# A change to a kernel

A Trainium2 kernel in Tile. Each change is traced through the code before it is run; then its result is given, and at the end why.

## The inputs

From the reference program:

~~~python
D_MODEL = 1024
BATCH = 1
SEQ = 512
DEPTH = 1
D_MIX = D_MODEL
D_PLE = 256
DA = D_MIX // 2
HA = 4
DA_V = DA // HA
DA_QK = DA_V // 2
DB = D_MIX - DA
HB = 16
DB_H = DB // HB
D_IN = 3 * DA + 3 * DB
GRID_W = 64
WIN_R = 8
WIN_C = 16
Q_COLS = 16
K_COLS = 32
ROPE_THETA = 10000.0
EPS = 1e-6
Q_BLOCK = 128
NEG = -1e30
N_GROUPS = 4
EXPERTS_PER_GROUP = 8
N_EXPERTS = N_GROUPS * EXPERTS_PER_GROUP
TOP_K = 2
D_EXPERT = 512
MOE_BLOCK = 128
DEPTH_2 = 2
CTX_LEN = 256
NORM_EPS = 1e-6
N_MIXERS = 2
GQA_HEADS = 16
GQA_KV_HEADS = 4
GQA_GROUP = GQA_HEADS // GQA_KV_HEADS
GQA_HEAD_DIM = 64
GQA_WIDTH = GQA_HEADS * GQA_HEAD_DIM
GQA_KV_WIDTH = GQA_KV_HEADS * GQA_HEAD_DIM
GQA_IN_COLS = 2 * GQA_KV_WIDTH + 2 * GQA_WIDTH
GQA_CTX_COLS = 2 * GQA_KV_WIDTH
MLA_HEADS = 16
MLA_NOPE = 64
MLA_ROPE = 32
MLA_V = 64
MLA_Q_LORA = 384
MLA_KV_LORA = 256
MLA_WIDTH = MLA_HEADS * MLA_V
MLA_CTX_COLS = MLA_KV_LORA + MLA_ROPE
MLA_IN_COLS = MLA_CTX_COLS + MLA_Q_LORA + MLA_WIDTH
def setup_inputs(seed=0):
    out = dict(first_inputs(seed))
    for name, value in second_inputs(seed + 1).items():
        if name != "x":
            out[name + "_2"] = value
    return out
def setup_inputs(seed=0):
    import zlib
    import numpy as np
    out = dict(_drawn_inputs(seed))
    spreads = {}
    factors = {'g_qa': 3.269,
     'g_ka': 3.58,
     'lam_k2': 8.0,
     'g_qb': 8.0,
     'g_kb': 8.0,
     'rpb': 2.919,
     'g_plg': 8.0,
     'g_ple': 6.802,
     'ctx_2': 7.205,
     'c_ctx_2': 2.834,
     'l0_b_mod_2': 8.0,
     'l0_norm_2': 8.0,
     'l0_q_norm_2': 8.0,
     'l0_k_norm_2': 8.0,
     'l1_b_mod_2': 8.0,
     'l1_norm_2': 8.0,
     'l1_kv_a_norm_2': 8.0,
     'l1_q_a_norm_2': 8.0,
     'l1_w_q_b_2': 4.831,
     'l1_q_norm_2': 8.0,
     'l1_k_nope_norm_2': 8.0,
     'l1_k_rope_norm_2': 8.0}
    for name, (base, spread) in spreads.items():
        noise = np.random.default_rng([zlib.crc32(name.encode()), seed]).standard_normal(out[name].shape)
        drawn = base * np.exp(spread * noise) if base else spread * noise
        out[name] = __import__('jax').numpy.asarray(drawn.astype(out[name].dtype))
    for name, factor in factors.items():
        out[name] = (out[name] * factor).astype(out[name].dtype)
    return out
~~~

## The kernel

This version passes the check below. Parts that the changes do not touch are left out, as marked.

~~~python
import math
from contextlib import ExitStack
from itertools import chain
import concourse.bass as bass
import concourse.tile as tile
from concourse import mybir
from concourse.bass import ds
from concourse.masks import make_identity
from concourse._compat import with_exitstack
F32 = mybir.dt.float32
F32R = mybir.dt.float32r
BF16 = mybir.dt.bfloat16
I32 = mybir.dt.int32
U32 = mybir.dt.uint32
AF = mybir.ActivationFunctionType
OP = mybir.AluOpType
AX = mybir.AxisListType
PSUM = bass.MemoryType.PSUM
DRAM = bass.MemoryType.DRAM
P = 128
S = 512
NC4 = S // P
D = 1024
L = 256
E = 32
FE = 512
SLOT = 64
NBLK = 48
EPS = 1e-6
NEG = -1e30
PADV = 4096.0
# ... lines 32 to 38 stand in the diff
    def __init__(self, tiles):
        self.t = tiles
    def hi(self, k, c):
        return self.t[c][0][:, k]
    def lo(self, k, c):
        return self.t[c][1][:, k]
class ByFeat:
    def __init__(self, tiles, per):
        self.t, self.per = tiles, per
    def hik(self, k):
        return self.t[k // self.per][:, 0, k % self.per]
    def lok(self, k):
        return self.t[k // self.per][:, 1, k % self.per]
    def hi(self, k, c):
        return self.hik(k)[:, c * P:(c + 1) * P]
    def lo(self, k, c):
        return self.lok(k)[:, c * P:(c + 1) * P]
@with_exitstack
def block_kernel(ctx: ExitStack, tc: tile.TileContext, I, out, dbg=None):
    nc = tc.nc
    dbg = dbg or (lambda name, ap: None)
    cst = ctx.enter_context(tc.tile_pool(name="cst", bufs=1))
    pool = {t: ctx.enter_context(tc.tile_pool(name=t, bufs=n)) for t, n in
            (("px", N_X), ("praw", N_RAW), ("pw", N_W), ("py", N_Y), ("pk", N_K), ("p2", N_2))}
    sm = ctx.enter_context(tc.tile_pool(name="sm", bufs=2))
    dr = ctx.enter_context(tc.tile_pool(name="dr", bufs=1, space=DRAM))
    psS = ctx.enter_context(tc.tile_pool(name="psS", bufs=2, space=PSUM))
    psT = ctx.enter_context(tc.tile_pool(name="psT", bufs=2, space=PSUM))
    psD = ctx.enter_context(tc.tile_pool(name="psD", bufs=2, space=PSUM))
    def allocator(p):
        def f(shape, dt=F32, name=p):
            return pool[p].tile(shape, dt, name=name, tag=p)
        return f
    XT, RAW, W, Y, K3, T2 = (allocator(p) for p in pool)
    def SM(shape, tag, dt=F32, bufs=2):
        return sm.tile(shape, dt, name=tag, tag=tag, bufs=bufs)
    def S2():
        return psS.tile([P, 2, 512], F32, name="s2", tag="s2")
    def T1(dt=F32):
        return psT.tile([P, 512], dt, name="t1", tag="t1")
    def D1(dt=F32):
        return psD.tile([P, 512], dt, name="d1", tag="d1")
    def TP(dt=F32):
        return (D1 if beside[0] else T1)(dt)
    beside = [False]
    def ap_of(src, offset, dims):
        return bass.AP(tensor=src.tensor, offset=src.offset + offset, ap=dims)
    def row_bc(src, n, offset=0):
        return ap_of(src, offset, [[0, P], [1, n]])
    def load(dst, src):
        nc.sync.dma_start(dst, src)
    store = load
    def rows(c):
        return slice(c * P, (c + 1) * P)
    def mm(o, l, r, start, stop):
        nc.tensor.matmul(o, l, r, start=start, stop=stop)
    def tr(o, x):
        nc.tensor.transpose(o, x, identr if x.dtype == F32R else ident)
    eng = {"act": nc.scalar, "dve": nc.vector, "pool": nc.gpsimd}
    held = dict.fromkeys(eng, 0.0)
    def busy(**us):
        for e, t in us.items():
            held[e] += t
        top = max(held.values()) - 4.0
        for e in held:
            held[e] = max(held[e], top)
    def share(**us):
        e = min(us, key=lambda e: held[e] + us[e])
        busy(**{e: us[e]})
        return eng[e]
    def kcols(ap):
        return math.prod(ap.shape[1:]) / 1000
    def copy(o, i):
        e = share(act=0.06 + 0.83 * kcols(o), dve=0.07 + 1.04 * kcols(o))
        (e.copy if e is nc.scalar else e.tensor_copy)(o, i)
    def sub_lo(lo, x, hi):
        nc.vector.tensor_tensor(lo, x, hi.bitcast(F32), op=OP.subtract)
    def split2(hi, lo, x):
        e = share(act=0.1 + 0.83 * kcols(hi), dve=0.07 + 0.8 * kcols(hi))
        (e.copy if e is nc.scalar else e.tensor_copy)(hi, x)
        e = share(dve=0.07 + 1.04 * kcols(hi), pool=0.1 + 2.3 * kcols(hi))
        e.tensor_tensor(lo, x, hi.bitcast(F32), op=OP.subtract)
    def rsq(ssq, n, inv_n):
        m, y, u = (SM([P, n], t, bufs=3) for t in ("rs_m", "rs_y", "rs_u"))
        nc.vector.tensor_scalar(m, ssq, inv_n, EPS, op0=OP.mult, op1=OP.add)
        if n <= 4:
            nc.gpsimd.tensor_tensor(y, m, mhalf.to_broadcast([P, n]), op=OP.pow)
            return y
        nc.vector.tensor_scalar(y.bitcast(I32), m.bitcast(I32), 1, None, op0=OP.logical_shift_right)
        nc.vector.tensor_scalar(y.bitcast(I32), y.bitcast(I32), -1, 0x5F3759DF, op0=OP.mult, op1=OP.add)
        for _ in range(3):
            nc.vector.scalar_tensor_tensor(u, m, -0.5, y, op0=OP.mult, op1=OP.mult)
            nc.vector.tensor_mul(u, u, y)
            nc.vector.scalar_tensor_tensor(y, u, 1.5, y, op0=OP.add, op1=OP.mult)
        return y
# ... lines 134 to 140 stand in the diff
            while 2 * len(self.raw) < self.nk and n != 0:
                k0 = 2 * len(self.raw)
                kn = min(2, self.nk - k0)
                t = RAW([P, kn, self.ncol], name="raw")
                o = 0
                for c0, m in self.ranges:
                    load(t[:, :, o:o + m], self.view[:, k0:k0 + kn, c0:c0 + m])
                    o += m
                self.raw.append(t)
                n = n and n - 1
            return self
# ... lines 152 to 163 stand in the diff
        def chunk(self, c):
# ... lines 165 to 171 stand in the diff
            self.evac(c, o)
    lo_flip, lo_mod = [0], [4]
    def run_blocks(ds_, done=None, nxt=()):
        for _ in blocks(ds_, done, nxt):
            pass
    def blocks(ds_, done=None, nxt=()):
        q = list(ds_) + list(nxt)
        q[0].load().split()
        for i, d in enumerate(ds_):
            n = q[i + 1] if i + 1 < len(q) else None
            for c in range(d.ntc):
                if n is not None and c == max(0, d.ntc - 2):
                    n.load().split()
                d.chunk(c)
                yield
            if done:
                done(i)
                yield
    def run_groups(make, step=None):
        for _ in group_steps(make):
            if step:
                step()
    def split_late(d, units):
        n = [0]
        def step():
            n[0] += 1
            if n[0] == units - 5:
                d.load()
            if n[0] > units - 4:
                d.split(1)
        return step
    def group_steps(make):
        late = []
        pos = [0, 0]
        def advance(lag):
            if len(late) - pos[0] > lag:
                late[pos[0]][0]()
                pos[0] += 1
            if pos[0] - pos[1] > 1:
                late[pos[1]][1]()
                pos[1] += 1
        cur = make[0]()
        for f in cur[0]:
            f()
        for i in range(len(make)):
            _, n, st, end, lag = cur
# ... lines 218 to 220 left out
            for c in range(n):
# ... lines 222 to 228 left out
                late.append((lambda st=st, c=c: st[1](c), values))
# ... lines 230 to 243 left out
    def prepared(make, others, *keep):
        for _ in range(keep[0]):
# ... lines 246 to 250 left out
        for _ in range(keep[1]):
            next(others, None)
        return lambda: ([], *rest)
    def ahead(prep):
        runs = []
        for f in prep:
            if f.__name__ == "stage":
                runs.append([[f], []])
            else:
                runs[-1][1].append(f)
# ... lines 261 to 267 left out
    def make_X(y, nk, dst=None):
        hi, lo = dst or (XT([P, nk, P], F32R, name=s) for s in ("Xhi", "Xlo"))
        for k0 in range(0, nk, 4):
# ... lines 271 to 275 left out
            nc.scalar.copy(hi[:, k0:k0 + kn], pv)
            sub_lo(lo[:, k0:k0 + kn], pv, hi[:, k0:k0 + kn])
        return hi, lo
    def make_Xs(ys, nk):
        per = 1024 // (nk * P)
        X = []
        for c, y in enumerate(ys):
            if c % per == 0:
                t = [Y([P, min(per, len(ys) - c), nk, P], F32R, name=s) for s in ("Xhi", "Xlo")]
            X.append(make_X(y, nk, [u[:, c % per] for u in t]))
# ... lines 286 to 292 left out
    def bcast_h(g, nh):
        return g[:, None, :].to_broadcast([P, nh, g.shape[-1]])
    def rope(y, A, Bt, q):
        nh, d = y.shape[1], y.shape[2]
# ... lines 297 to 326 left out
    def stack(dst, src, ntc, view=None):
        for c0 in range(0, ntc, 4):
            cn = min(4, ntc - c0)
            ps = TP(F32R)
            for c in range(cn):
                x = src(c0 + c)
                tr(ps[:x.shape[1], c * P:(c + 1) * P], x)
            ps = ps[:x.shape[1], :cn * P].bitcast(F32)
# ... lines 335 to 346 left out
    junk = cst.tile([P, D], BF16, name="junk")
# ... lines 348 to 350 left out
    xn_d = dr.tile([S, D], F32, name="xn_d")
    h_d = dr.tile([S, D], F32, name="h_d")
    h3_d = dr.tile([S, D], F32, name="h3_d")
    x1_d = dr.tile([S, D], F32, name="x1_d")
    sg_d = dr.tile([S, D], F32, name="sg_d")
    y_d = dr.tile([2 * S * 2, 512], F32, name="y_d")
    mod_d = [dr.tile([2, 3 * D], F32, name=f"mod{i}") for i in range(2)]
    kv0_d = dr.tile([2, L, 256], F32, name="kv0_d")
    kvc_d = dr.tile([2, L, D], F32, name="kvc_d")
    def attn_pair(ntc, nk, prep, scores, v, gate, OT, k_out, lag):
# ... lines 361 to 364 left out
        def A(c):
# ... lines 366 to 368 left out
            for h in range(2):
# ... lines 370 to 372 left out
                p = ((W, RAW if PR2 == "RAW" else W)[h] if nk > 512 else T2)([P, nk], name="pr")
                nc.scalar.activation(p, ps, AF.Exp, bias=st[:, h:h + 1],
                                     accum_out=sums[:, c, h:h + 1])
                pr.append(p)
# ... lines 377 to 379 left out
        def turn(c):
            pr = prs.pop(c)
            if c % g == 0:
                PT.append([(W if nk > 512 else T2)([P, 4, g * P], name="PT") for _ in range(2 * nkc // 4)])
# ... lines 384 to 388 left out
        def values(c):
            if not po:
                po.append(D1())
            if (c + 1) % g:
                return
            pt = PT.pop(0)
# ... lines 395 to 418 left out
    def split_stack(dst, parts, ntc, dup, alloc=None, outs=None, flip=False):
        alloc = alloc or (T2 if ntc <= 4 else K3)
        d = parts[0].shape[-1]
        r = P // d - (d == 32)
        tiles = []
        def stage():
            tiles.append(alloc([P, ntc, r, d], F32R, name="stg"))
            o = 0
            for p in parts:
                split_rows(tiles[0][:, o:o + p.shape[1]], p, "qk"[(dup == "k") != flip])
                o += p.shape[1]
        def turn(i):
            def f():
                s = outs[i] if outs else alloc([P, ntc * P], F32R, name="stk")
                t = tiles[0].rearrange("p c a d -> p c (a d)")
                n = 64 if i else r * d
                s = s[64:] if i and flip else s[:n]
                dst.append(s)
                stack(s, lambda c: t[:, c, :n] if flip else t[:, c, r * d - n:], ntc)
            return f
        return [stage] + [turn(i) for i in range(2 if dup == "k" and d == 64 else 1)]
    def split_rows(t, x, dup):
        def at(i):
            return t[:, :, i] if len(t.shape) == 4 else t[:, :, :, i]
        hi, lo = (0, 1) if dup == "q" else (1, 0)
        split2(at(hi), at(lo), x)
        if t.shape[-2] == 3:
            e = share(act=0.1 + 0.83 * kcols(x), dve=0.07 + 0.5 * kcols(x))
            (e.copy if e is nc.scalar else e.tensor_copy)(at(2), at(hi).bitcast(F32))
    def segments(nk):
        return [(0, nk)] if nk <= 512 else [(0, nk - 512), (nk - 512, 512)]
    def qk_scores(q, k, nk, kr=None, flip=False):
        def f(h, c, ps):
            for o, n in segments(nk):
                a = 64 if flip and h else 0
                ops = [(q[h][0], k[h][0]), (q[h][0][a:a + 64], k[h][1])]
                if kr is not None:
                    ops.append((q[h][1], kr))
                for i, (a, b) in enumerate(ops):
                    mm(ps[:, o:o + n], a[:, rows(c)], b[:, o:o + n], i == 0, i == len(ops) - 1)
        return f
    w0v = I["l0_w_in_2"].rearrange("(p c) n -> p c n", c=8)
    w1v = I["l1_w_in_2"].rearrange("(p c) n -> p c n", c=8)
    kvb_v = I["l1_w_kv_b_2"].rearrange("(p c) n -> p c n", c=2)
    qb_v = I["l1_w_q_b_2"].rearrange("(p c) n -> p c n", c=3)
    def mod_row(l, i, which):
        t = Y([P, D], name="mrow")
        load(t, row_bc(mod_d[l], D, (i * 3 + which) * D))
        return t
    def ada_X(x, A, Bs):
        r = row_norm(x, D)
        y = Y([P, D], name="ly")
# ... lines 471 to 473 left out
    def mod_layer(l, cv):
        wv = I[f"l{l}_w_mod_2"].rearrange("(p c) n -> p c n", c=8)
        bm = Y([P, 8, P], name="bm")
        nc.vector.memset(bm, 0.0)
        for i in range(2):
            load(bm[i::32], I[f"bm{l}"])
# ... lines 480 to 499 left out
    def heads4(lo, n, d):
        return lambda ps: ps[:, lo:lo + n].rearrange("p (h d) -> p h d", h=4)[:, :, :d]
# ... lines 502 to 533 left out
    def router(lg, res):
        V = nc.vector
        room = [None, 1024]
        def new(shape, dt=F32):
            n = math.prod(shape[1:])
# ... lines 539 to 544 left out
            if len(shape) == 3:
                t = t.rearrange("p (a b) -> p a b", a=shape[1])
            if len(shape) == 4:
                t = t.rearrange("p (a b c) -> p a b c", a=shape[1], b=shape[2])
# ... lines 549 to 566 left out
        def b3(ap, shape):
            return ap.unsqueeze(2).to_broadcast(shape)
        gl, el = lg[:, :, 0:4], lg[:, :, 4:36].rearrange("p c (g e) -> p c e g", g=4)
        gm, gsum, gate, vm = [new([P, NC4]) for _ in range(4)]
        gs, ge, gv, oh = [new([P, NC4, 4]) for _ in range(4)]
        V.tensor_reduce(gm, gl, op=OP.max, axis=AX.X)
        V.tensor_tensor(gs, gl, b3(gm, [P, NC4, 4]), op=OP.subtract)
# ... lines 574 to 595 left out
        V.tensor_tensor(e2, m8[:, :, 1], m8[:, :, 0], op=OP.subtract)
# ... lines 597 to 614 left out
        pos, qv, ovb, col, sl = [new([P, 8]) for _ in range(5)]
        V.tensor_tensor(t, OH, ps[:, 0, :256].rearrange("p (i e) -> p i e", i=8), op=OP.mult)
        V.tensor_reduce(pos, t, op=OP.add, axis=AX.X)
        cnt, nblk, inc, exc = [new([P, E]) for _ in range(4)]
# ... lines 619 to 623 left out
        V.tensor_tensor(exc, inc, nblk, op=OP.subtract)
# ... lines 625 to 631 left out
        V.scalar_tensor_tensor(ovb, ovb, 31.0, exf, op0=OP.add, op1=OP.subtract)
# ... lines 633 to 642 left out
        V.scalar_tensor_tensor(cpf, cpf, 64.0, sl, op0=OP.mult, op1=OP.add)
        OG, OS = new([P, 8, P]), new([P, 8, P])
        V.tensor_tensor(OG, i128[:, None, :].to_broadcast([P, 8, P]), b3(cpf, [P, 8, P]), op=OP.is_equal)
        V.tensor_tensor(OS, i64.rearrange("p a s -> p (a s)")[:, None, :].to_broadcast([P, 8, P]),
                        b3(sl, [P, 8, P]), op=OP.is_equal)
        CG, CS = new([P, 8, NBLK // 2]), new([P, 8, NBLK])
        for t_, w, cc, vv in ((CG, NBLK // 2, chf, vtok), (CS, NBLK, col, vrow)):
            V.tensor_tensor(t_, i128[:, None, :w].to_broadcast([P, 8, w]), b3(cc, [P, 8, w]), op=OP.is_equal)
            V.tensor_tensor(t_, t_, b3(vv.rearrange("p k c -> p (k c)"), [P, 8, w]), op=OP.mult)
        ps = S2()
        for i in range(8):
            mm(ps[:, 0, :NBLK // 2], OG[:, i], CG[:, i], i == 0, i == 7)
        for i in range(8):
            mm(ps[:, 1, :NBLK], OS[:, i], CS[:, i], i == 0, i == 7)
        gidx = cst.tile([P, NBLK // 2], I32, name="gidx")
        sidx = cst.tile([P, NBLK], I32, name="sidx")
        V.tensor_scalar(gidx, ps[:, 0, :NBLK // 2], PADV, None, op0=OP.add)
        V.tensor_scalar(sidx, ps[:, 1, :NBLK], 2 * PADV, half, op0=OP.add, op1=OP.add)
        a, b = new([P, 16, E]), new([P, 16, E])
        ib = b3(i128[:, :16], [P, 16, E])
        V.tensor_tensor(a, exc[:, None, :].to_broadcast([P, 16, E]), ib, op=OP.is_le)
        V.tensor_tensor(b, inc[:, None, :].to_broadcast([P, 16, E]), ib, op=OP.is_gt)
        V.tensor_tensor(a, a, b, op=OP.mult)
        V.tensor_tensor(a, a, i128[:, None, :E].to_broadcast([P, 16, E]), op=OP.mult)
        oe = new([P, 16])
        V.tensor_reduce(oe, a, op=OP.add, axis=AX.X)
        ovf_e = cst.tile([P, 16], I32, name="ovf_e")
        novf = cst.tile([P, 1], I32, name="novf")
        V.tensor_copy(ovf_e, oe)
        V.tensor_copy(novf, inc[:, E - 1:E])
        res.extend((wts, gidx, sidx, ovf_e, novf))
    def ctx_path(cx):
        for c in range(2):
            load(cx[c], I["ctx_2"][rows(c), :])
        A, Bs = mod_row(0, 1, 1), mod_row(0, 1, 0)
        X = ByTok([ada_X(cx[c], A, Bs) for c in range(2)])
        g0 = SM([P, 256], "g0", bufs=1)
        load(g0, row_bc(I["R2"], 256))
        qg, kg = g0[:, 0:64], g0[:, 128:192]
        nc.vector.tensor_scalar(qg, qg, 0.125, None, op0=OP.mult)
        yk = T2([P, 2, 4, 64], name="cyk")
        vc = T2([P, 2, 256], name="cvc")
        def gain(g):
            return lambda c, y: nc.gpsimd.tensor_tensor(y, y, bcast_h(g, 4), op=OP.mult)
# ... lines 687 to 692 stand in the diff
            yield
            for c in range(2):
                d.chunk(c)
            if done:
                done()
            yield
        blk, done = gqa_kv(X, 2, yk, vc, gain(kg), ps)
        yield from block(blk, done)
        store(kv0_d[0].rearrange("(c p) n -> p c n", p=P), yk.rearrange("p c h d -> p c (h d)"))
        store(kv0_d[1].rearrange("(c p) n -> p c n", p=P), vc)
        OT = ByFeat([XT([P, 2, 2, L], F32R, name="cot") for _ in range(4)], 2)
        for hk in range(4):
            yq = T2([P, 2, 4, 64], name="cyq")
            sg = T2([P, 2, 256], name="csg")
            blk, done = gqa_group(X, 2, hk, yq, sg, gain(qg), ps)
            yield from block(blk, done)
            kS = []
            def pair(pr):
                qS = [[], []]
                prep = split_stack(kS, [yk[:, :, hk]], 2, "k") if pr == 0 else []
                for h in range(2):
                    prep += split_stack(qS[h], [yq[:, :, 2 * pr + h]], 2, "q")
                return attn_pair(2, L, prep, qk_scores(qS, [kS, kS], L), lambda kc, h: vc[:, kc, hk * 64:(hk + 1) * 64],
                                 lambda: sg[:, :, pr * P:(pr + 1) * P].rearrange("p c (h d) -> p c h d", h=2),
                                 OT, 2 * hk + pr, LAG_C)
            yield from group_steps([lambda pr=pr: pair(pr) for pr in range(2)])
        G = mod_row(0, 1, 2)
        wov = I["l0_w_out_2"].rearrange("(c p) n -> p c n", p=P)
        for b in range(2):
            cols = slice(b * 512, (b + 1) * 512)
            def evac(c, ps):
                t = T2([P, 512], name="cy")
                nc.vector.tensor_tensor(t, ps, G[:, cols], op=OP.mult)
                nc.gpsimd.tensor_tensor(cx[c][:, cols], cx[c][:, cols], t, op=OP.add)
            yield from block(Dense(wov, 8, [(b * 512, 512)], OT, 2, evac, ps))
        for c in range(2):
            dbg(f"ctx1_{c}", cx[c])
        A, Bs = mod_row(1, 1, 1), mod_row(1, 1, 0)
        X = ByTok([ada_X(cx[c], A, Bs) for c in range(2)])
        ya = [T2([P, 256], name="cya") for _ in range(2)]
        g1 = Y([P, 896], name="g1")
        load(g1, row_bc(I["R3"], 896))
        blk, done = mla_in(X, 2, ya, krc, g1[:, 256:512], g1[:, 0:32], None, ps)
        yield from block(blk, done)
# ... lines 737 to 746 left out
    w_in_v = I["w_in"].rearrange("(p c) n -> p c n", c=8)
# ... lines 748 to 750 left out
    for c in range(NC4):
        x = Y([P, D], name="xc")
        load(x, I["x"][rows(c), :])
        xs.append(x)
        if c == 0:
            gmix = Y([P, D], name="gmix")
            load(gmix, row_bc(I["g_mix"], D))
# ... lines 758 to 761 left out
    load(R1, row_bc(I["R1"], 576))
    tabd = Y([P, 2, NC4, 64], name="tabd")
    load(tabd, I["tab_d"])
    Xt = []
    for c in range(NC4):
        r = row_norm(xs[c], D)
        scaled(xs[c], xs[c], r, gmix)
        Xt.append(make_X(xs[c], 8))
# ... lines 770 to 782 left out
    nc.vector.tensor_tensor(lams[:, 2:3], lams[:, 1:2], lams[:, 0:1], op=OP.subtract)
    nc.vector.tensor_scalar(neglam, lams[:, 2:3], -0.2, None, op0=OP.add)
    gsub = cst.tile([P, 1], F32, name="gsub")
    load(gsub, ap_of(I["g_sub"], 0, [[1, P], [1, 1]]))
# ... lines 787 to 789 left out
    def two(name):
        t = [Y([P, 2, 512], name=name) for _ in range(2)]
        def f(c):
            return t[c // 2][:, c % 2]
# ... lines 794 to 801 left out
    for i, (y, rt) in enumerate(((yqa, rq), (yka, rk))):
        def fin(c, y_, rt=rt):
            rope(y_, rt[:, 0, c], rt[:, 1, c], 32)
        ev, dn = head_norm(lambda c, y=y: vh(y(c), 8), 8, 64, lambda ps: vh(ps, 8), fin)
        blk[i].evac = ev
        dones.append(dn)
    blk[2].evac = lambda c, ps: copy(va(c), ps)
    dones.append(lambda: None)
    run_blocks(blk[:3], lambda i: dones[i](), blk[3:4])
    colm = cst.tile([P, 3, 32], F32, name="colm")
    load(colm, I["colm"])
    for j, off in enumerate((31, 23, 15)):
        load(raw_d[j].rearrange("c h d k -> (h d) c k"), ap_of(I["rpb"], off, [[64, 240], [-1, 16], [1, 32]]))
# ... lines 815 to 818 left out
    OT = ByFeat([XT([P, 2, 1, 512], F32R, name="ot") for _ in range(8)], 1)
    def diff_head(h):
        st = [[], []]
        prep = []
        qt = W([P, 2, 512], F32R, name="dq")
        for m in range(2):
            kt = W([P, 2, 512], F32R, name="dk")
            for y, kind, o in ((yqa, "q", [qt[:, m]]), (yka, "k", [kt[:, 0], kt[:, 1]])):
                prep += split_stack(st[m], [vh2(t, 8)[:, :, 2 * h + m] for t in y.t], NC4, kind,
                                    K3 if kind == "k" else None, o)
        r1 = SM([P, NC4], "dr1", bufs=3)
        po, pms = [], {}
        def A(c):
# ... lines 832 to 838 left out
            pm = W([P, 2, 512], name="pm")
# ... lines 840 to 848 left out
        def turn(c):
            pm = pms.pop(c)
# ... lines 851 to 856 left out
        def values(c):
            if not po:
                po.append(D1())
            WT = pms.pop(c)
# ... lines 861 to 895 left out
    load(c2, I["c2s"])
# ... lines 897 to 905 left out
    def windows():
        for j in range(4):
# ... lines 908 to 910 left out
            vt.append(v)
    def nbr_group(g):
# ... lines 913 to 915 left out
        sq_, sk_ = [[] for _ in range(4)], [[] for _ in range(4)]
        hs = slice(4 * g, 4 * g + 4)
        tq, tk = [], []
        def stage_of(y, u, to, dup):
            def stage():
                t = K3([P, 2, 4, 3, 32], F32R, name="nstg")
                split_rows(t, y.t[u].rearrange("p c (h d) -> p c h d", h=16)[:, :, hs], dup)
                to.append(t.rearrange("p c h a d -> p c h (a d)"))
            return stage
        def turn_of(i, to, dst, box, dup):
            def turn():
                if i % 2 == 0:
                    box.append(W([P, 2, 512], F32R, name="n" + dup))
                s = box[-1][:96, i % 2]
                dst[i].append(s)
# ... lines 931 to 943 left out
        def A(j):
# ... lines 945 to 955 left out
            sc = W([P, 4, 256], name="nsb")
            t = SM([P, 4, 4], "nst", bufs=4)
            for i in range(4):
                nc.vector.tensor_tensor_reduce(out=sc[:, i], in0=ps[:, i], in1=bj[:, i], scale=1.0, scalar=-3e38,
                                               op0=OP.add, op1=OP.max, accum_out=t[:, 0, i:i + 1])
            nc.vector.tensor_scalar(t[:, 1], t[:, 0], -1.0, None, op0=OP.mult)
            for i in range(4):
                nc.scalar.activation(sc[:, i], sc[:, i], AF.Exp, bias=t[:, 1, i:i + 1], accum_out=t[:, 2, i:i + 1])
            nc.vector.reciprocal(t[:, 3], t[:, 2])
            rb = T2([P, 4, 32], name="rb")
            nc.gpsimd.tensor_copy(rb, t[:, 3].unsqueeze(2).to_broadcast([P, 4, 32]))
            scs[j] = sc, rb
            busy(act=2.0, dve=1.6, pool=0.55)
        def turn(j):
            if not po:
                po.extend((D1(), T2([P, 512], name="rT")))
            sc, rb = scs.pop(j)
            pT = W([P, 2, 4, P], name="npT")
            for kt in range(2):
                ps2 = T1()
                for i in range(4):
                    tr(ps2[:, rows(i)], sc[:, i, rows(kt)])
                copy(pT[:, kt], ps2.rearrange("p (i q) -> p i q", i=4))
            ps2 = TP()
            tr(ps2[:, :P], rb.rearrange("p i d -> p (i d)"))
            copy(po[1][:, rows(j)], ps2[:, :P])
            scs[j] = pT
        def values(j):
            pT = scs.pop(j)
            for kt in range(2):
                for i in range(4):
                    hd = 4 * g + i
                    mm(po[0][32 * i:32 * i + 32, rows(j)], vt[j][:, kt, hd * 32:(hd + 1) * 32], pT[:, kt, i],
                       kt == 0, kt == 1)
        def end():
            o, rT = po
            nc.vector.tensor_tensor(rT, o, rT, op=OP.mult)
            src = rT.rearrange("p (j c r) -> p r j c", j=4, r=8)
            hv = OT.hik(4 + g)
            lv = OT.lok(4 + g)
            split2(*[v.rearrange("p (r j c) -> p r j c", r=8, j=4) for v in (hv, lv)], src)
        return prep, 4, (A, turn, values), end, LAG_N
    beside[0] = False
    fill, units = mods(), [0]
# ... lines 1000 to 1015 stand in the diff
    load(wr, I["w_r"])
    gffn = Y([P, D], name="gffn")
    load(gffn, row_bc(I["g_ffn"], D))
    hx = []
    for c in range(NC4):
        hx.append(Y([P, D], name="hx"))
        load(hx[c], I["x"][rows(c), :])
    lg = cst.tile([P, NC4, 36], F32, name="lg")
    res = []
    rout = router(lg, res)
    def wo_evac(b):
        cols = slice(b * 512, (b + 1) * 512)
        def f(c, ps):
            nc.vector.tensor_tensor(hx[c][:, cols], ps, hx[c][:, cols], op=OP.add)
            if b == 0:
                return
            store(h_d[rows(c), :], hx[c])
            dbg(f"h1_{c}", hx[c])
            r = row_norm(hx[c], D)
            xn = Y([P, D], name="xn")
            scaled(xn, hx[c], r, gffn)
            store(xn_d[rows(c), :], xn)
            xT = Y([P, 8, P], name="rxT")
            for k0 in (0, 4):
                ps = T1()
                for k in range(4):
                    tr(ps[:, rows(k)], xn[:, k0 + k::8])
                copy(xT[:, k0:k0 + 4], ps.rearrange("p (k t) -> p k t", k=4))
            pl = T1()
            for k in range(8):
                mm(pl[:, :36], xT[:, k], wr[:, k], k == 0, k == 7)
            nc.vector.tensor_copy(lg[:, c], pl[:, :36])
        return f
    for b in range(2):
        b_out[b].evac = wo_evac(b)
    run_blocks(b_out)
    for _ in rout:
# ... lines 1053 to 1068 stand in the diff
        for o, wt in ((0, w1t), (256, w3t)):
            for k in range(8):
                for g in range(2):
                    mm(ps[g * 64:(g + 1) * 64, o:o + 256], xT(k), wt(k)[:, g * 256:(g + 1) * 256], k == 0, k == 7)
        th = T2([P, 512], name="eth")
        nc.scalar.activation(th[:, :256], ps[:, :256], AF.Tanh, scale=0.5)
        nc.vector.scalar_tensor_tensor(th[:, 256:], th[:, :256], 1.0, ps[:, :256], op0=OP.add, op1=OP.mult)
        nc.vector.scalar_tensor_tensor(th[:, :256], th[:, 256:], 0.5, ps[:, 256:], op0=OP.mult, op1=OP.mult)
        yield
        pT = T1()
        for c in range(4):
            tr(pT[:64, rows(c)], th[:, c:256:4])
        hT = T2([P, 4, SLOT], name="ehT")
        pTv = pT[:64].rearrange("p (c g s) -> p c g s", c=4, g=2)
        nc.scalar.copy(hT[:64], pTv[:, :, 0])
        nc.vector.tensor_copy(hT[64:], pTv[:, :, 1])
        py = D1()
        for c in range(4):
            for g in range(2):
                mm(py[g * 64:(g + 1) * 64], hT[:, c], w2t(c)[:, g * 512:(g + 1) * 512], c == 0, c == 3)
        y = T2([P, 512], name="ey")
        copy(y, py)
        nc.gpsimd.indirect_dma_start(out=y_d, out_offset=bass.IndirectOffsetOnAxis(ap=idx, axis=0), in_=y,
                                     in_offset=None, bounds_check=4 * S - 1, oob_is_err=False)
        yield
    def rows_T(x):
        xT = Y([P, 8, P], name="exT")
        for k0 in (0, 4):
            ps = T1()
            for k in range(4):
                tr(ps[:, rows(k)], x[:, k0 + k::8])
            copy(xT[:, k0:k0 + 4], ps.rearrange("p (k s) -> p k s", k=4))
        return xT
    xg = [Y([P, D], name="xg") for _ in range(2)]
    for x in xg:
        nc.vector.memset(x, 0.0)
    def gather(x, idx):
        nc.gpsimd.indirect_dma_start(out=x, out_offset=None, in_=xn_d,
                                     in_offset=bass.IndirectOffsetOnAxis(ap=idx, axis=0),
                                     bounds_check=S - 1, oob_is_err=False)
    def overflow():
# ... lines 1110 to 1117 stand in the diff
            xo = Y([P, D], name="xo")
            nc.vector.memset(xo, 0.0)
            gather(xo, ix[:, 1:2])
            xTo = rows_T(xo)
            for _ in expert(w, lambda k: xTo[:, k, 0:64], ix[:, 0:1]):
                pass
    def ple():
        wpv = I["w_ple"].rearrange("(p c) n -> p c n", c=2)
        blks = [Dense(wpv, 2, [(b * 512, 512)]).load().split() for b in range(2)]
        gple = Y([P, D], name="gple")
        load(gple, row_bc(I["g_ple"], D))
        xp = []
        for c in range(NC4):
            x = T2([P, 256], name="px")
            load(x, I["p"][rows(c), :])
            xp.append(x)
        Xp = make_Xs(xp, 2)
        yield
        for b, d in enumerate(blks):
            d.X = Xp
            d.evac = lambda c, ps, b=b: copy(us[c][b], ps)
        for c in range(NC4):
            us.append([(K3 if c < 3 else T2)([P, 512], name="pu") for _ in range(2)])
            ssq = SM([P, 2], "ussq")
            for b in range(2):
                blks[b].chunk(c)
                nc.scalar.activation(junk[:, :512], us[c][b], AF.Square, accum_out=ssq[:, b:b + 1])
            nc.vector.tensor_tensor(ssq[:, 0:1], ssq[:, 0:1], ssq[:, 1:2], op=OP.add)
            r = rsq(ssq[:, 0:1], 1, 1.0 / D)
            nc.vector.tensor_scalar(r, r, 0.5, None, op0=OP.mult)
            for b in range(2):
                scaled(us[c][b], us[c][b], r, gple[:, b * 512:(b + 1) * 512])
            yield
    def due(e):
        return int(CTX_RATE * max(0, e + 1 - CTX_FROM) + CTX_MORE * max(0, e - CTX_LATE)) - paid[0]
# ... lines 1153 to 1166 stand in the diff
    gather(xg[0], gidx[:, 0:1])
    overflow()
    for e in range(E):
        w = weights(e)
        if e % 2 == 0:
            x = xg[(e // 2) % 2]
            if e:
                gather(x, gidx[:, e // 2:e // 2 + 1])
            xT = rows_T(x)
        if e == E - 1:
            gplg = Y([P, D], name="gplg")
            load(gplg, row_bc(I["g_plg"], D))
            h2 = [Y([P, D], name="h2") for _ in range(NC4)]
            for c in range(NC4):
                load(h2[c], h_d[rows(c), :])
        cur = expert(w, lambda k, xT=xT, e=e: xT[:, k, (e % 2) * 64:(e % 2) * 64 + 64], sidx[:, e:e + 1])
        next(cur)
        for _ in last or ():
            pass
        last = cur
        while due(e) > 0:
            paid[0] += 1
            next(filler, None)
    for _ in last:
        pass
    for _ in filler:
        pass
    Xt = []
    for c in range(NC4):
        h = h2[c]
        for k in range(2):
            yk = Y([P, D], name="yk")
            load(yk, y_d[(k * S + c * P) * 2:(k * S + (c + 1) * P) * 2, :].rearrange("(p g) n -> p (g n)", g=2))
            nc.vector.scalar_tensor_tensor(h, yk, wts[:, k, c:c + 1], h, op0=OP.mult, op1=OP.add)
        dbg(f"h2_{c}", h)
        r = row_norm(h, D)
        x = Y([P, D], name="xp")
        scaled(x, h, r, gplg)
        Xt.append(make_X(x, 8))
    X = ByTok(Xt)
    A, Bs = mod_row(0, 0, 1), mod_row(0, 0, 0)
    Xt = []
    def plg_evac(b):
        cols = slice(b * 512, (b + 1) * 512)
        def f(c, ps):
            th = T2([P, 512], name="pth")
            nc.scalar.activation(th, ps, AF.Tanh, scale=0.5)
            nc.vector.scalar_tensor_tensor(th, th, 1.0, us[c][b], op0=OP.add, op1=OP.mult)
            nc.vector.tensor_tensor(h2[c][:, cols], h2[c][:, cols], th, op=OP.add)
            if b:
                dbg(f"h3_{c}", h2[c])
                store(h3_d[rows(c), :], h2[c])
                Xt.append(ada_X(h2[c], A, Bs))
        return f
    wkv = Dense(w0v, 8, [(0, 512)])
    for b, d in enumerate(b_plg):
# ... lines 1223 to 1226 left out
    load(R2, row_bc(I["R2"], 256))
    taba = Y([P, 2, NC4, 64], name="taba")
    load(taba, I["tab_a"])
# ... lines 1230 to 1241 left out
    for hk in range(4):
        yq = Y([P, NC4, 4, 64], name="gyq")
        sg = Y([P, NC4, 256], name="gsg")
        qg.append((yq, sg))
        pieces.append(gqa_group(X, NC4, hk, yq, sg, rope_fin(rq, 16)))
    wkv.X, wkv.evac = X, pieces[0][0].evac
    qkv = blocks([wkv] + [d for d, _ in pieces[1:]], lambda i: pieces[i][1]())
    def v_of(vc, vx, hd):
        return lambda kc: (vc[:, kc] if kc < 2 else vx[:, kc - 2])[:, hd * 64:(hd + 1) * 64]
    OT = ByFeat([XT([P, 2, 1, 512], F32R, name="ot") for _ in range(8)], 1)
    wov = I["l0_w_out_2"].rearrange("(c p) n -> p c n", p=P)
# ... lines 1253 to 1267 left out
    b_out = [Dense(wov, 8, [(b * 512, 512)], OT, place=() if b else [Y] * 8) for b in range(2)]
# ... lines 1269 to 1276 left out
    def residual(l, src, bs, fin, nxt=()):
        G = mod_row(l, 0, 2)
        hx = []
        for c in range(NC4):
            hx.append(Y([P, D], name="hx"))
            load(hx[c], src[rows(c), :])
        def evac(b):
            cols = slice(b * 512, (b + 1) * 512)
            def f(c, ps):
                t = T2([P, 512], name="gy")
                nc.vector.tensor_tensor(t, ps, G[:, cols], op=OP.mult)
                (nc.vector if b else nc.gpsimd).tensor_tensor(hx[c][:, cols], hx[c][:, cols], t, op=OP.add)
                fin(c, hx[c], cols, b)
# ... lines 1290 to 1295 left out
    def fin0(c, x, cols, b):
        if b:
            dbg(f"x1_{c}", x)
            store(x1_d[rows(c), :], x)
            Xt.append(ada_X(x, A, Bs))
# ... lines 1301 to 1304 left out
    load(R3, row_bc(I["R3"], 896))
    tabb = T2([P, 2, NC4, 32], name="tabb")
    load(tabb, I["tab_b"])
# ... lines 1308 to 1314 left out
    ya = [T2([P, 256], name="ya") for _ in range(NC4)]
    krx = cst.tile([P, NC4, 32], F32, name="krx")
    b_in, d_in = mla_in(X, NC4, ya, krx, kvg, None, rk)
    yqa = [T2([P, 384], name="yqa") for _ in range(NC4)]
# ... lines 1319 to 1324 left out
        def f(c, ps):
            t = T2([P, 512], name="sg")
            twice_silu(t, ps, 512)
            store(sg_d[rows(c), b * 512:(b + 1) * 512], t)
# ... lines 1329 to 1331 left out
    OT = ByFeat([XT([P, 2, 1, 512], F32R, name="ot") for _ in range(8)], 1)
    def mla_group(hg):
# ... lines 1334 to 1339 left out
        yq = [Y([P, 2, 4, 96], name="yq") for _ in range(2)]
# ... lines 1341 to 1343 left out
        ev, dn = head_norm(lambda c: yq[c // 2][:, c % 2], 4, 96,
                           lambda ps: ps.rearrange("p (h d) -> p h d", h=4), fin)
        blq = Dense(qb_v, 3, [(hg * 384, 384)], lat.get("q"), NC4, ev)
# ... lines 1347 to 1373 left out
    def mla_pair(hg, pr):
        if pr == 0 and hg:
            for _ in rest[hg]:
# ... lines 1377 to 1383 left out
        def stage():
# ... lines 1385 to 1387 left out
            sg.append(t)
        prep = [stage]
        kT = [K3([P, 768], F32R, name="kS") for _ in range(3)]
        for h in range(2):
            hd = 2 * pr + h
            prep += split_stack(kS[h], [ykc[:, :, hd], yk[:, :, hd]], 6, "k", (K3 if ko == 0 else XT if ko < 4 else Y),
# ... lines 1394 to 1400 left out
    wov1 = I["l1_w_out_2"].rearrange("(c p) n -> p c n", p=P)
    b_out = [Dense(wov1, 8, [(b * 512, 512)], OT, place=() if b else [Y] * 8) for b in range(2)]
    late = split_late(b_out[0], 32)
    def mla_step():
# ... lines 1405 to 1407 left out
        if g < 4 and rest[g]:
            for _ in range(MLA_ST):
# ... lines 1410 to 1417 left out
def shape_constants():
# ... lines 1419 to 1436 left out
    for v, j in enumerate((0, 1, 3)):
# ... lines 1438 to 1475 left out
def kernel(**inputs):
# ... lines 1477 to 1480 left out
    I = {n: nc.dram_tensor("in_" + n, a.shape, mybir.dt.from_np(a.dtype), kind="ExternalInput").ap()
         for n, a in arrays.items()}
    out = nc.dram_tensor("out", (S, D), F32, kind="ExternalOutput").ap()
    with tile.TileContext(nc, schedule_with_timeline_sim=True) as tc:
        block_kernel(tc, I, out)
    r = _run(nc, [{"in_" + n: a for n, a in arrays.items()}], core_ids=[0])
    return r.results[0]["out"].reshape(1, S, D)
~~~

## The check

Each version is built for the chip and then run in the instruction-level simulator with its race detector on. The run must end, and the outputs must be finite and agree with the reference within bounds. A version can fail by a data race, a semaphore race, a deadlock, NaN or inf, wrong values, a read of memory that it has not written, or a refusal by the build. The simulator fills memory that was never written with NaN and refuses most reads of bytes that still belong to an earlier tile. Tile gives a tile its slot at its first write; tiles of one tag take their slots in the order in which the code first writes them, while other ready work may be reordered; a deadlock over slots is found when the kernel is built. The race detector takes semaphore waits and drains, with what follows from them, as order. Queue order serves between TensorE's matmuls and transposes, except in the row-tile case below; on another engine it does not order a compute instruction's write after an earlier compute instruction's read, whatever the distance. It also counts as data races, when nothing orders them, two engines on one PSUM bank and 32-partition quadrant, reads included; two matmuls from different row tiles of one tiling mode into one bank and quadrant; and two Pool instructions in which different Q7 cores both read or both write the same 16 partitions, the cores being counted from each operand's start partition. A wait on an engine's compute instruction covers its earlier compute instructions. Most reads of SBUF or PSUM bytes last written under another tensor's name are refused, padding included.

## Change 1, to the kernel above

~~~diff
--- before.py
+++ after.py
@@ -32,7 +32,7 @@
 LAG_D, LAG_N, LAG_C, LAG_G, LAG_M = 2, 2, 1, 3, 2
 N_X, N_RAW, N_W, N_Y, N_K, N_2 = 8, 4, 11, 14, 6, 12
 PREP_LEAD = 2
-CTX_FROM = 2; OVF_RAW = 0
+CTX_FROM = 2; CTX_FINE = 3; EARLY = 40
 OVF_AT, CTX_RATE, MOD_FROM = 2, 1.7, 8
 PR2 = "RAW"; CTX_MORE, CTX_LATE = 0, 24; GQA_PRE = 14, 0; MLA_PRE = 25, 0; MLA_ST = 3
 class ByTok:
@@ -134,7 +134,7 @@
     class Dense:
         def __init__(self, view, nk, ranges, X=None, ntc=NC4, evac=None, ps=None, place=()):
             self.view, self.nk, self.ranges, self.X, self.ntc, self.evac = view, nk, ranges, X, ntc, evac
-            self.place = list(place)
+            self.place, self.fine = list(place), 0
             self.ncol = sum(n for _, n in ranges)
             self.raw, self.sp, self.ps = [], [], ps or D1
         def load(self, n=None):
@@ -152,12 +152,18 @@
         def split(self, n=None):
             while len(self.sp) < len(self.raw) and n != 0:
                 src = self.raw[len(self.sp)]
-                hi, lo = ((self.place.pop(0) if self.place else W)(list(src.shape), F32R, name=s)
-                          for s in ("whi", "wlo"))
+                hi = (self.place.pop(0) if self.place else W)(list(src.shape), F32R, name="whi")
                 nc.scalar.copy(hi, src)
                 lo_flip[0] += 1
-                (nc.vector if lo_flip[0] % lo_mod[0] == 0 else nc.gpsimd).tensor_tensor(
-                    lo, src, hi.bitcast(F32), op=OP.subtract)
+                e = nc.vector if lo_flip[0] % lo_mod[0] == 0 else nc.gpsimd
+                if len(self.sp) < self.fine:
+                    lo = [K3([P, self.ncol], F32R, name="wlo") for _ in range(src.shape[1])]
+                    for k, t in enumerate(lo):
+                        e.tensor_tensor(t, src[:, k], hi[:, k].bitcast(F32), op=OP.subtract)
+                else:
+                    t = (self.place.pop(0) if self.place else W)(list(src.shape), F32R, name="wlo")
+                    e.tensor_tensor(t, src, hi.bitcast(F32), op=OP.subtract)
+                    lo = [t[:, k] for k in range(src.shape[1])]
                 self.sp.append((hi, lo))
                 n = n and n - 1
             return self
@@ -165,7 +171,7 @@
             o = self.ps()[:, :self.ncol]
             X, nk = self.X, self.nk
             for k in range(nk):
-                hi, lo = (t[:, k % 2] for t in self.sp[k // 2])
+                hi, lo = self.sp[k // 2][0][:, k % 2], self.sp[k // 2][1][k % 2]
                 mm(o, X.hi(k, c), hi, k == 0, False)
                 mm(o, X.hi(k, c), lo, False, False)
                 mm(o, X.lo(k, c), hi, False, k == nk - 1)
@@ -687,6 +693,7 @@
         def ps():
             return S2()[:, 0]
         def block(d, done=None):
+            d.fine = CTX_FINE
             d.load()
             yield
             d.split()
@@ -1000,16 +1007,32 @@
     w_out_v = I["w_out"].rearrange("(c p) n -> p c n", p=P)
     b_out = [Dense(w_out_v, 8, [(b * 512, 512)], OT, place=() if b else [Y] * 6) for b in range(2)]
     late = split_late(b_out[0], 32)
+    w13 = [I[n].rearrange("e (p c) n -> e p c n", c=8) for n in ("w1", "w3")]
+    w2v = I["w2"].rearrange("e (p c) n -> e p c n", c=4)
+    early = {}
+    def matrix(v, place=None):
+        rows_ = []
+        for alloc, n in place or ([(W, 2)] * 4 if v.shape[1] == 8 else [(Y, 1)] * 4):
+            t = alloc([P, n, v.shape[2]], name="we")
+            load(t, v[:, len(rows_):len(rows_) + n])
+            rows_ += [t[:, i] for i in range(n)]
+        return lambda k: rows_[k]
+    def early_weights():
+        early[0] = [matrix(w13[0][0], [(K3, 1)] * 6 + [(T2, 1)] * 2), matrix(w13[1][0], [(T2, 1)] * 6 + [(W, 2)])]
     def mod_step():
         units[0] += 1
         if units[0] > MOD_FROM:
             next(fill, None)
         late()
+        if units[0] == EARLY:
+            early_weights()
     run_groups([lambda h=h: diff_head(h) for h in range(4)] + [lambda g=g: nbr_group(g) for g in range(4)],
                mod_step)
     beside[0] = False
     for _ in fill:
         pass
+    if not early:
+        early_weights()
     for k in range(8):
         dbg(f"ot{k}", (OT.hik(k), OT.lok(k)))
     wr = Y([P, 8, 36], name="wr")
@@ -1053,16 +1076,15 @@
         pass
     wts, gidx, sidx, ovf_e, novf = res
     dbg("wts", wts)
-    w13 = [I[n].rearrange("e (p c) n -> e p c n", c=8) for n in ("w1", "w3")]
-    w2v = I["w2"].rearrange("e (p c) n -> e p c n", c=4)
     cx = [Y([P, D], name="cx") for _ in range(2)]
-    def matrix(v, n, place=()):
-        ts, place = [], list(place)
-        for i in range(v.shape[1] // n):
-            t = (place.pop(0) if place else W if n == 2 else Y)([P, n, v.shape[2]], name="we")
-            load(t, v[:, n * i:n * i + n])
-            ts.append(t)
-        return lambda k: ts[k // n][:, k % n]
+    def passing(v, alloc):
+        box = [None, None]
+        def f(k):
+            if box[0] != k:
+                box[:] = k, alloc([P, v.shape[2]], name="wp")
+                load(box[1], v[:, k])
+            return box[1]
+        return f
     def expert(w, xT, idx):
         w1t, w3t, w2t = w
         ps = D1()
@@ -1110,8 +1132,7 @@
         n_over = nc.values_load(novf[0:1, 0:1], min_val=0, max_val=16)
         with tc.For_i(0, n_over, 1) as iv:
             ev = nc.sync.value_load(ovf_e[0:1, ds(iv, 1)], min_val=0, max_val=E - 1)
-            w = [matrix(a[ds(ev, 1)].rearrange("o p c n -> p (o c) n"), 1, q)
-                 for a, q in ((w13[0], [K3] * 6 + [T2] * 2), (w13[1], [T2] * 8), (w2v, []))]
+            w = [passing(a[ds(ev, 1)].rearrange("o p c n -> p (o c) n"), q) for a, q in zip((*w13, w2v), (T2, T2, Y))]
             ix = SM([P, 2], "oix", I32)
             nc.vector.tensor_copy(ix[:, 0:1], sidx[:, ds(iv + E, 1)])
             nc.vector.tensor_scalar(ix[:, 1:2], ix[:, 0:1], 1, S - 1, op0=OP.logical_shift_right, op1=OP.bitwise_and)
@@ -1153,14 +1174,14 @@
     us, paid = [], [0]
     filler = chain(ctx_path(cx), ple())
     last = None
-    ws = {0: [matrix(w13[0][0], 2), matrix(w13[1][0], 2), matrix(w2v[0], 1)],
-          1: [matrix(w13[0][1], 2, [RAW] * 4), matrix(w13[1][1], 2, [W] * 3 + [Y])],
-          2: [matrix(w13[0][2], 2, [XT] * 4), matrix(w13[1][2], 2, [XT] * 4)]}
+    ws = {0: early[0] + [matrix(w2v[0])],
+          1: [matrix(w13[0][1], [(RAW, 2)] * 4), matrix(w13[1][1])],
+          2: [matrix(w, [(XT, 2)] * 4) for w in (w13[0][2], w13[1][2])]}
     def weights(e):
         w = ws.setdefault(e, [])
         for i, v in enumerate((*w13, w2v)):
             if len(w) <= i:
-                w.append(matrix(v[e], 1 if i == 2 else 2))
+                w.append(matrix(v[e]))
         return w
     w_plg_v = I["w_plg"].rearrange("(p c) n -> p c n", c=8)
     b_plg = [Dense(w_plg_v, 8, [(b * 512, 512)]) for b in range(2)]
~~~

### Trace

1. The hunks, in order.
- Constants: `OVF_RAW` goes, `CTX_FINE = 3` and `EARLY = 40` come.
- `Dense.__init__`: `fine` starts at 0.
- `split`: for the first `fine` raw tiles, lo becomes one `K3` tile [P, ncol] per k-row; otherwise one `W`/place tile.
- `chunk`: lo is indexed as a list.
- `block` in `ctx_path`: `d.fine = 3`.
- `w13`, `w2v`, `matrix` move up; `early_weights` loads expert 0's w1 into 6 `K3` + 2 `T2`, w3 into 6 `T2` + 1 `W`, at step 40 or after the attention.
- `passing`: one tile per k, loaded on demand.
- `overflow`: uses `passing` with `T2`, `T2`, `Y`.
- `ws`: expert 0 takes `early[0]`; expert 1's w3 takes 4 `W`.

2. Constants. `OVF_RAW` has no use in the printed lines; a use in left-out lines cannot be seen. With 8 groups of 4 chunks and `split_late(b_out[0], 32)`, about 32 steps are expected. If 40 is not reached, `if not early: early_weights()` fires after the attention and after `fill` is drained. The step loop is partly left out, so the exact count is not known.

3. `split` and `chunk` indexing. The generator in the old code popped hi and then lo; the new code pops in the same order when `fine` is 0. `b_out[0]` with `[Y] * 6`: pairs 0 to 2 go to `Y`, pair 3 takes 2 `W`. `self.sp[k // 2][1][k % 2]` gives `t[:, k % 2]`, as before. For nk = 3, the last raw has kn = 1, the list has one entry, and k = 2 reads index 0. Fine lo: [P, ncol] f32r with ncol ≤ 512 is 2 KiB, below the 3 KiB `kT` tile [P, 768] of tag pk, so no slot grows. Each `lo[k]` is written in full by its `tensor_tensor` before `chunk` reads it.

4. `matrix` shapes. w1 view per expert is [128, 8, 512]. Row counts: 6+2 = 8; 6+2 = 8; default 4×2 = 8; w2 [128, 4, 1024] with 4×1 = 4. `len(rows_)` walks 0,1,…,7 (early w1), 0,1,…,6 (early w3, the last load a pair), 0,2,4,6 (default) or 0,1,2,3 (w2). `rows_[k]` equals the old `ts[k // n][:, k % n]`. A `K3` or `T2` tile [P,1,512] f32 is 2 KiB, the size the old overflow placed there.

5. Slots while the early weights are held. They are live until expert 0's first matmuls: 6 of 6 pk, 8 of 12 p2, 1 of 11 pw.
- pk: does anything allocate `K3` before expert 0 runs? `wo_evac` uses `Y` and `T1`; `b_out` has `fine` 0. `overflow` no longer uses `K3`. The router's `new` allocator is left out; its `room` of 1024 floats is 4 KiB.
- The filler starts at `due(e) > 0`: e = 2 gives int(1.7 × 1) = 1, after `next(cur)` of experts 0 to 2, so pk is free again by then.
- If step 40 does fall inside the last neighbourhood group, its `K3` staging was written earlier in program order and its readers do not wait on the weights. `T2` there needs `rT` and up to a few `rb` against 4 free slots; the pipeline lines are left out.
- pw through `b_out`: 2 for block 0, 8 for block 1, 1 early: 11 of 11. It fits exactly.

6. pw at the experts. `ws`: early 1 + expert 1's w3 4 = 5, against 8 + 3 = 11 before. Expert 2 sits in `XT`, expert 1's w1 in `RAW`. py: expert 0's w2 takes 4 `Y` as before, and the one `Y` for expert 1's w3 goes. Pressure falls at this point.

7. `passing` inside the loop. `expert` calls `wt(k)` for g = 0, 1 at each k: k = 0, g = 0 allocates and loads, g = 1 returns `box[1]`. k = 7 is the eighth tile; w3 has its own box. Each tile is read only by its two matmuls, so 16 `T2` tiles rotate through 4 free slots: load 4 waits on the matmuls of k = 0, which need `xTo` and tile 0 only. Does the gather chain depend on a stalled load? `gather` is a GpSimd DMA, `rows_T` is TensorE plus copies in `Y`, and none waits on a `wp` tile. Afterwards `th`, `hT`, `y` need at most 3 `T2`. w2: 4 `Y` tiles [P,1024], one per c, where the old loop held all 4 together. The source `v[:, k]` is [128, 512] for w1 and w3 and [128, 1024] for w2, with the offset in a register from `nc.sync.value_load`, and `load` issues on `nc.sync`. The tiles are written by that DMA, in full, before the matmul reads them.

8. PSUM flags in `expert` are unchanged. The g halves write partitions 0–63 and 64–127, separate quadrants; the w1 group finishes at k = 7 before w3's start clears the bits, which the Trainium skill's "PSUM — Partial Sum Buffer" states leaves the data in place.

9. pk inside `ctx_path`. An nk = 8 block has 4 raws; the first 3 take 2 `K3` each: 6 of 6. Is any other `K3` tile live then? `split_stack` with ntc = 2 picks `T2` by `T2 if ntc <= 4 else K3`; `attn_pair` with nk = 256 uses `T2`. `block` runs `d.split()`, all chunks and `done()` before the next block, so each block's 6 tiles are released by matmuls written before the next split. Those matmuls need this block's hi, lo and X only. `ple` takes 6 `K3` for `us` only after `ctx_path` is exhausted by `chain`, and its blocks have `fine` 0. Lines 737 to 746 (the context's kv_b blocks, nk = 2, 2 `K3`) are left out; `kvc_d` suggests a DRAM store there, which is not confirmed.

10. pw with the filler: a context block now takes 4 hi + 1 lo = 5 `W`, down from 8. An expert from 3 on takes 8 `W` in order of writing: 5 + 8 = 13 > 11, against 16 before. Does it lock? `block` yields between split and chunks. With the 5 held, expert e+1's loads come next in program order, needing 8 with 6 free. w1's 4 tiles and two of w3's fit; the w1 matmuls come first and release 4 slots, so the last two loads proceed. With 8 held, 3 free also rotated in k order. No cycle forms.

11. Engines. The new lo writes are SBUF-to-SBUF `tensor_tensor` on VectorE or GpSimd, all operands from partition 0, on disjoint tiles, so each Q7 core keeps its own 16 partitions. The reads of `hi` follow the ScalarE copy through Tile's dependency tracking.

12. Weighing. No printed line gives a certain fault. Possible faults rank as a slot deadlock first, then a build refusal over tiles in the dynamic loop. The riskiest new access is the six-of-six `K3` holding by the early weights and by fine splits; it is closed by the `overflow` line that moves to `(T2, T2, Y)` and by `alloc = alloc or (T2 if ntc <= 4 else K3)`. The version is expected to pass.

Verdict before the run: it passes the check (chance of passing: 62 in 100).

### Result

The version deadlocked.

~~~text
DeadlockException: Deadlock detected!
Tile raw_4582 (needed by I-4583, InstDMACopy from kernel.py::89) is waiting for a slot of tag 'praw' of pool 'praw' (bufs=4); all of that tag's slots are held by we_4129, we_4131, we_4133, we_4135.
Tile we_4602 (needed by I-4603, InstDMACopy from kernel.py::89) is waiting for a slot of tag 'pw' of pool 'pw' (bufs=11); all of that tag's slots are held by we_3612, we_4137, we_4139, we_4141, we_4143, we_4590, we_4592, we_4594, we_4596, we_4598, we_4600.
Tile wp_4221 (needed by I-4178, BassTileLoopBlock from kernel.py::1133) is waiting for a slot of tag 'p2' of pool 'p2' (bufs=12); only 8 of that tag's slots are held (by we_3596, we_3598, we_3600, we_3602, we_3604, we_3606, we_3608, we_3610), but this control-flow block can't start until as many are free as its body uses.
If the tiles on a line above must be live at the same time, raise bufs= for their tag or give some of them another tag.
  line 1505, in kernel: with tile.TileContext(nc, schedule_with_timeline_sim=True) as tc:
~~~

## Trying a fix

The message's p2 line is the root: the loop block of `overflow` cannot start because `we_3596` to `we_3610`, eight early T2 tiles of expert 0, hold 8 of 12 slots. Its body writes 16 `wp` tiles in T2 plus `eth`, `ehT` and `ey`: 19 writes, and its demand is counted before it starts, so it cannot rotate through the 4 free slots. Expert 0's matmuls, which free the eight, are written after `overflow()` and take D1 and T1 tiles behind the body's. The raw and W lines follow from that. `passing` with T2, beside `early_weights`, set it off. A repair must bound the distinct tiles. Two reloaded tiles per matrix do so; W for w1 and w3 leaves T2 only three tiles. W has 6 free: 11 minus `we_3612` and `we_4137` to `we_4143`.

~~~diff
--- before.py
+++ after.py
@@ -1079,10 +1079,11 @@
     cx = [Y([P, D], name="cx") for _ in range(2)]
     def passing(v, alloc):
-        box = [None, None]
+        box = [None]
+        ts = [alloc([P, v.shape[2]], name="wp") for _ in range(2)]
         def f(k):
             if box[0] != k:
-                box[:] = k, alloc([P, v.shape[2]], name="wp")
-                load(box[1], v[:, k])
-            return box[1]
+                box[0] = k
+                load(ts[k % 2], v[:, k])
+            return ts[k % 2]
         return f
     def expert(w, xT, idx):
@@ -1133,5 +1134,5 @@
         with tc.For_i(0, n_over, 1) as iv:
             ev = nc.sync.value_load(ovf_e[0:1, ds(iv, 1)], min_val=0, max_val=E - 1)
-            w = [passing(a[ds(ev, 1)].rearrange("o p c n -> p (o c) n"), q) for a, q in zip((*w13, w2v), (T2, T2, Y))]
+            w = [passing(a[ds(ev, 1)].rearrange("o p c n -> p (o c) n"), q) for a, q in zip((*w13, w2v), (W, W, Y))]
             ix = SM([P, 2], "oix", I32)
             nc.vector.tensor_copy(ix[:, 0:1], sidx[:, ds(iv + E, 1)])
~~~

The body now needs 3 T2 tiles against 4 free, 4 W against 6 free, and 4 Y: `xo`, `exT` and two `wp`. Expert 0's two weight matrices can stay in place across the block. Each reload waits for the two matmuls of k minus 2 through tracked accesses. The new risks are the W demand ahead of expert 3's loads and a later pk or pw deadlock in left-out context lines that this one hid. The counts favour a pass. Chance of passing: 77 in 100.

The patched version passed the check.

The run confirms that the loop block starts with the early tiles still held and that no hidden deadlock follows. It was not run on a chip. The patch cures the fault for the check and keeps the early weights, the fine splits and the loading on demand in `overflow`. It replaces the change's one tile per k by two per matrix and moves w1 and w3 from `T2` to `W`. It gives up load depth in the overflow loop: two tiles per matrix, and up to four `W` slots no longer free for later loads. The try's "A repair must bound the distinct tiles" is too strong: holding no early `T2` tiles across the loop is another place to act. Neither hunk was tested alone.

## Why change 1 failed

The rule comes from the message: a control-flow block "can't start until as many are free as its body uses". Tiles of one tag are also first written in code order, so nothing written after `overflow()` on the body's tags can go first to free the slots.

Before the change the body wrote 10 + 3 p2 tiles, but `ws` kept expert 0's weights in `W` and `Y`, so no weights stood in p2 across the loop.

On a chip. The build stops while the instructions are being ordered, so no program exists and nothing reaches a chip.

The trace in hindsight. Step 7 went wrong: "16 `T2` tiles rotate through 4 free slots". It took tiles inside `tc.For_i` to get slots one at a time, as in unrolled code. The counts were already in the trace: step 5 had "8 of 12 p2" held until expert 0, and step 7 had the body's tiles. Step 5 asked what competes for pk before expert 0 runs, but never asked the same of p2 at the loop. Step 6's "Pressure falls at this point" covered only pw and py.

Step 12 took the `(T2, T2, Y)` line as closing the risk, when that line put all 16 tiles of w1 and w3 on the crowded tag. It ranked a slot deadlock first, rightly, but "No printed line gives a certain fault" does not hold under the rule in the message. Its second suspicion, a refusal over tiles in the dynamic loop, does not occur: the patched version still allocates and loads there.

To carry over. When a change keeps tiles live across a `tc.For_i` block or alters the tiles its body allocates, compare per tag the slots free at loop entry with the slots its body uses. The body's tile count is only an upper bound on that, since the original's 13 p2 tiles passed with 12 slots. Do not assume that the block can start with fewer free slots and rotate through them.
